# A change to a kernel

A Trainium2 kernel in raw Bass. Each change is traced through the code before it is run; then its result is given, and at the end why.

## The inputs

From the reference program:

~~~python
D_MODEL = 1024
BATCH = 1
SEQ = 1024
DEPTH = 1
DEC_BATCH = 8
DEC_SEQ = 1
PAST_LEN = 8192
PAGE_SIZE = 128
D_MIX = D_MODEL
D_HGRN = D_MIX // 2
D_S5 = D_MIX - D_HGRN
HGRN_HEAD_DIM = 128
HGRN_HEADS = D_HGRN // HGRN_HEAD_DIM
HGRN_CHUNK = 64
S5_GROUP_CH = 16
S5_GROUPS = D_S5 // S5_GROUP_CH
S5_STATE = 64
D_FF = ((8 * D_MODEL // 3 + 127) // 128) * 128
CONV_W = 3
D_IN_PROJ = 4 * D_HGRN + D_S5
ALPHA = (2 * DEPTH) ** 0.25
BETA = (8 * DEPTH) ** -0.25
LN_EPS = 1e-5
RMS_EPS = 1e-6
F_FLOOR = 1e-20
kernel_name = "hymba_hgrn2_s5_convffn_deepnorm_step"
~~~

The reference program's inputs, by name, type and shape:

~~~text
x_prompt: float32 [1, 1024, 1024]
x_sample: float32 [8, 1, 1024]
state_hgrn: float32 [1, 8, 4, 128, 128]
state_s5_re: float32 [1, 8, 32, 64]
state_s5_im: float32 [1, 8, 32, 64]
cache_ffn_conv: float32 [1, 8, 2, 5632]
w_in: float32 [1, 1024, 2560]
hgrn_lb_logits: float32 [1, 512]
hgrn_norm_g: float32 [1, 128]
s5_lambda_re: float32 [1, 32, 64]
s5_lambda_im: float32 [1, 32, 64]
s5_log_dt: float32 [1, 32]
s5_b_re: float32 [1, 32, 64, 16]
s5_b_im: float32 [1, 32, 64, 16]
s5_c_re: float32 [1, 32, 16, 64]
s5_c_im: float32 [1, 32, 16, 64]
s5_d: float32 [1, 512]
w_glu: float32 [1, 512, 512]
w_out: float32 [1, 1024, 1024]
ln1_g: float32 [1, 1024]
ln1_b: float32 [1, 1024]
w_ffn_up: float32 [1, 1024, 5632]
ffn_conv_w: float32 [1, 3, 5632]
ffn_conv_b: float32 [1, 5632]
w_ffn_down: float32 [1, 2816, 1024]
ln2_g: float32 [1, 1024]
ln2_b: float32 [1, 1024]
~~~

## The kernel

This version passes the check below. Parts that the changes do not touch are left out, as marked.

~~~python
import concourse.bass as bass
from concourse import mybir
from contextlib import ExitStack
F32 = mybir.dt.float32
F32R = mybir.dt.float32r
ALU = mybir.AluOpType
ACT = mybir.ActivationFunctionType
P = 128
D = 1024
KD = D // P
TP = 1024
NS = 8
# ... lines 13 to 16 left out
CH = 128
NC = TP // CH
# ... lines 19 to 43 left out
LEVELS = [1, 2, 4, 8, 16, 32, 64]
LAST = [(m, b) for m in range(2) for b in range(NB)] + [(m, b) for b in range(NB) for m in range(2, KD)]
HELD = 2 * NB
ACT_LEVEL = 6
HB = CH // 2
SB = CH // 4
# ... lines 50 to 83 left out
def order():
# ... lines 85 to 180 left out
    values = iter(range(NC + 1))
# ... lines 182 to 199 left out
    for h in range(HEADS):
        for l in range(len(LEVELS) + 1):
            o.append(("level", h, l))
# ... lines 203 to 210 left out
def with_splits(o):
    out, due = [], []
    for s in o:
        out.append(s)
        if s[0] in ("part", "level", "values", "kt", "kv", "o"):
# ... lines 216 to 223 left out
def bank_uses():
# ... lines 225 to 227 left out
    for s in ORDER:
        if s[0] == "level":
# ... lines 230 to 240 left out
    return {name: (i % 2, i // 2) for i, name in enumerate(names)}
# ... lines 242 to 258 left out
def stages():
    out = [("up", j) for j in range(PARTS[0][1])]
    for q, (j0, nk) in enumerate(PARTS[1:]):
# ... lines 262 to 272 left out
HI_COUNT = {w: i + 1 for i, w in enumerate(JOBS)}
LO_COUNT = {w: i + 1 for kinds in (("combo",), ("tile", "down", "last")) for i, w in enumerate(w for w in JOBS if w[0] in kinds)}
SUM_COUNT = {("combo", j, x): len(SUMS) * (j - PLAIN) + i + 1 for j in range(PLAIN, JT) for i, x in enumerate(SUMS)}
# ... lines 276 to 281 left out
def part_of(j):
    return max(q for q, (j0, _) in enumerate(PARTS) if j0 <= j)
# ... lines 284 to 302 left out
    before, user = {}, {}
# ... lines 304 to 312 left out
class Lane:
    def __init__(self, eng, own):
        self.eng, self.own, self.count, self.last = eng, own, {}, None
    def __call__(self, ins, event=None, by=1):
# ... lines 317 to 320 left out
        sem = self.own if event is None else event
        ins.then_inc(sem, by)
        key = id(sem)
        self.count[key] = self.count.get(key, 0) + by
        self.last = (sem, self.count[key])
        return self.last
    def sync(self, token=None):
        token = token or self.last
        if token:
            self.eng.wait_ge(*token)
def layer(nc, xT, w_units, w_v, w_glu, w_out, w_up, w_dn, s5q, s5p, dskip, lbl, normg, lnp, convp, s0, cache_old,
          yT, hp, s5st, cache_new, hs, cache_row0):
    ctx = ExitStack()
    with ctx:
        def sb(name, shape, dt=F32, c=ctx):
            return c.enter_context(nc.sbuf_tensor(name, shape, dt))
        def sem(name):
            return ctx.enter_context(nc.semaphore(name))
        XH, XL = sb("XH", [P, KD, T], F32R), sb("XL", [P, KD, T], F32R)
        raw = [sb(f"raw{i}", [P, KD * P]) for i in range(2)]
        wh = [sb(f"wh{i}", [P, KD * P], F32R) for i in range(2)]
        p0 = ExitStack()
        WS = [sb(f"WS{i}", [P, KD * P], F32, p0) for i in range(2)]
        p0.close()
        wl = [sb(f"wl{i}", [P, KD * P], F32R) for i in range(2)]
        ident = sb("ident", [P, P])
        ones_rms = sb("ones_rms", [P, P])
        ones_ln = sb("ones_ln", [P, P])
        eps_rms, eps_ln = sb("eps_rms", [P, 1]), sb("eps_ln", [P, 1])
        lb, oml, lbt = sb("lb", [P, HEADS]), sb("oml", [P, HEADS]), sb("lbt", [P, 3, HEADS])
# ... lines 351 to 357 stand in the diff
        WVH, WVL = sb("WVH", [P, KD, 512], F32R, pa), sb("WVL", [P, KD, 512], F32R, pa)
        U = sb("U", [P, GC, UC], F32, pa)
        TM = sb("TM", [P, GC, P], F32, pa)
        BT = [sb(f"BT{i}", [P, PR, P], F32, pa) for i in range(2)]
        prm = [sb(f"prm{i}", [P, 320], F32, pa) for i in range(2)]
        lam = sb("lam", [P, 3, G // 2], F32, pa)
        CA = [sb(f"CA{i}", [P, PR, L + 1, 16], F32, pa) for i in range(2)]
        E = sb("E", [P, 2, PR, NL], F32, pa)
        PW = sb("PW", [P, 2, G // 2, L + 1], F32, pa)
        G5 = [sb(f"G5{i}", [P, PR, NL], F32, pa) for i in range(2)]
# ... lines 368 to 373 stand in the diff
        bb = [sb(f"bb{i}", [P, PR, 16], F32, pa) for i in range(2)]
        s5o = sb("s5o", [P, 2, PR, NS + 1], F32, pa)
        ta5, tb5 = sb("ta5", [P, 1024], F32, pa), sb("tb5", [P, 1024], F32, pa)
        WB = [H5[i][:, :, NS + 1:NS + 1 + NL] for i in range(2)]
        pa.close()
        pb = ExitStack()
        def head(i):
            return {"FZ": sb(f"FZ{i}", [P, T], F32, pb), "Q": sb(f"Q{i}", [P, T], F32, pb),
                    "SG": sb(f"SG{i}", [P, T], F32, pb), "K": sb(f"K{i}", [P, T], F32, pb),
                    "QP": sb(f"QP{i}", [P, TP], F32, pb), "DP": sb(f"DP{i}", [P, TP], F32, pb),
                    "SC": sb(f"SC{i}", [P, NC, CH], F32, pb)}
        even = head(0)
        odd = {x: sb(f"{x}1", [P, NC, CH] if x == "SC" else [P, TP if x in ("QP", "DP") else T], F32, pb)
               for x in ("K", "FZ", "DP", "QP", "SC", "Q", "SG")}
# ... lines 388 to 393 stand in the diff
        VB = sb("VB", [P, NS, P], F32, pb)
        ybuf = sb("ybuf", [P, GC * (NS + NL)], F32, pb)
        sgm = sb("sgm", [P, T], F32, pb)
        zb = [x[:, 0:T] for x in (sgm, *st)]
        ys = [x[:, :].rearrange("p (t n) -> p n t", t=L) for x in (*st, ybuf)]
        pb.close()
        ph1.close()
        p2 = ExitStack()
        TR = sb("TR", [P, KD, T], F32R, p2)
        p2.close()
        R = sb("R", [P, KD, T])
        p2 = ExitStack()
        WOR = [sb(f"WOR{m}", [P, KD * P], F32, p2) for m in range(2, KD)]
        p2.close()
        p2 = ExitStack()
        WOL = [sb(f"WOL{m}", [P, KD * P], F32R, p2) for m in range(2, KD)]
        WOH = [sb(f"WOH{m}", [P, KD * P], F32R, p2) for m in range(2, KD)]
        p2.close()
        AH, AL = sb("AH", [P, NK, T], F32R), sb("AL", [P, NK, T], F32R)
        TH = sb("TH", [P, 4, KH, QW], F32R)
        RS = sb("RS", [P, T])
        sqacc = RS[:, 0:2 * CW].rearrange("p (i n) -> p i n", i=2)
        wh += [sb(f"wh{i}", [P, KD * P], F32R) for i in range(2, 4)]
        p2 = ExitStack()
        WS += [sb(f"WS{i}", [P, KD * P], F32, p2) for i in range(2, 4)]
        p2.close()
# ... lines 420 to 427 left out
        oscr = nc.dram_tensor("oscr", [HEADS, P, T], F32).ap()
        rscr = nc.dram_tensor("rscr", [KD, P, T], F32).ap()
        def sems(names):
            return (sem(x) for x in names.split())
        def two(name):
            return [sem(f"{name}{i}") for i in range(2)]
        loaded = two("loaded")
        hi_done, lo_done = sems("hi_done lo_done")
        mm_done = sem("mm_done")
        evac = two("evac")
        fill, free = two("fill"), two("free")
        act_own, dve_own, pool_own = sems("act_own dve_own pool_own")
        small_in, consts, dconsts, lbd, lbe = sems("small_in consts dconsts lbd lbe")
        row_in = [sem(f"row_in{i}") for i in range(KD)]
        w0_in, w0_hi, w0_lo = sems("w0_in w0_hi w0_lo")
        x_hi, x_lo = sems("x_hi x_lo")
        wv_hi, wv_lo, x_used = sems("wv_hi wv_lo x_used")
        st_out = [sem(f"st_out{i}") for i in range(3)]
        prm_in, (lam_in, u_in, t_in) = two("prm_in"), sems("lam_in u_in t_in")
        p_dt, p_e, p_ang, p_sin, wb_ready, ca_ready, k_ready = sems("p_dt p_e p_ang p_sin wb_ready ca_ready k_ready")
        h5_ready, ys_out, s5_full, s5_out = sems("h5_ready ys_out s5_full s5_out")
        fq_in, (sg_in, s0_in, hp_saved, hs_saved) = two("fq_in"), sems("sg_in s0_in hp_saved hs_saved")
# ... lines 450 to 455 stand in the diff
        oa_in = [sem(f"oa_in{i}") for i in range(HEADS - 1)]
        stage_in = [sem(f"stage_in{m}") for m in range(KD - 2)]
        wo_hi, wo_lo, out_done, out_evac = sems("wo_hi wo_lo out_done out_evac")
        acc1, mean1, xc1, sq1, sq1_low, sq_high = sems("acc1 mean1 xc1 sq1 sq1_low sq_high")
        var1, rstd1, t1, x1_hi, x1_lo, y_out = sems("var1 rstd1 t1 x1_hi x1_lo y_out")
        last_done, last_evac = sems("last_done last_evac")
        racc2, mean2, xc2, sq2, sq_used = sems("racc2 mean2 xc2 sq2 sq_used")
        var2, rstd2, t2, y_ready = sems("var2 rstd2 t2 y_ready")
        cp_in, cache_out = two("cp_in"), two("cache_out")
        halo, u_full, h0_ready, conv_done, silu_done = sems("halo u_full h0_ready conv_done silu_done")
        a_ready, a_hi, a_lo, row0_out = sems("a_ready a_hi a_lo row0_out")
        w_hi, c_lo, w_lo, w_sum = sems("w_hi c_lo w_lo w_sum")
        tile_done, group_done, down_done, piece, mix = sems("tile_done group_done down_done piece mix")
        h_full = two("h_full")
        rs_out = [sem(f"rs_out{i}") for i in range(4)]
        down_evac = sem("down_evac")
        r_saved = two("r_saved")
        t_sum, t_hi, t_lo = sems("t_sum t_hi t_lo")
        block = ctx.enter_context(nc.Block())
        def banks(slot):
            return psum[:, 3 * slot:3 * slot + 3, 0:CW]
        v_all = V[:, :, :].rearrange("p c n -> p (c n)")
        xb = [x[:, 0:T] for x in st] + [v_all[:, T * i:T * i + T] for i in range(X_BUFS - 3)]
        half_w = slice(0, KD * P // 2), slice(KD * P // 2, KD * P)
# ... lines 480 to 483 left out
        def filled(name):
            b, k = USES[name]
            return fill[b], k + 1
        def freed(name):
            b, k = USES[name]
            return free[b], k + 1
# ... lines 490 to 495 left out
        def block_of(j):
            return slice(SB * j, SB * j + SB)
        def keys(l):
            return SB - LEVELS[l - 1] if l > 1 else SB
        def blk(b):
            return slice(CW * b, CW * b + CW)
# ... lines 502 to 533 left out
        def quarter(b):
            return slice(QW * b, QW * b + QW)
# ... lines 536 to 567 left out
        def _(sp):
# ... lines 569 to 580 left out
            def load_u(c):
                sp.wait_ge(st_out[c % 3], 16 * (c // 3 + 1))
                if c == 0:
                    sp.wait_ge(consts, 1)
# ... lines 585 to 613 left out
            for step in ORDER:
# ... lines 615 to 632 left out
                elif kind == "s5_y" and step[2] == 2:
                    sp.wait_ge(s5_full, c + 1)
                    sp.dma_start(s5st[c], s5o[:, :, :, :]).then_inc(s5_out, 16)
                    sp.wait_ge(*freed(("s5_y", c, 3)))
                    sp.wait_ge(*freed(("s5_y", c, 2)))
                    sp.dma_start(yscr[c], Ysb[:, :, :].rearrange("p g n -> p (g n)")).then_inc(ys_out, 16)
                elif kind == "hp_load":
                    if c == 0:
                        sp.wait_ge(*filled(("values", NC, "")))
                    elif c >= 2:
                        sp.wait_ge(*filled(("o", c - 2, "s")))
                    for i, dst in enumerate((FZ, Q)):
# ... lines 645 to 654 left out
                elif kind == "values" and c == NC:
                    sp.wait_ge(*freed((kind, c, "")))
# ... lines 657 to 670 left out
                elif kind == "save":
                    sp.wait_ge(sn_ready, c + 1)
                    sp.dma_start(hs[:, c].rearrange("b d e -> d b e"), S0[:, :, :]).then_inc(hs_saved, 16)
                    sp.wait_ge(*freed(("kv", c, 1)))
                    sp.dma_start(hp[c], S_all[:, NC, :]).then_inc(hp_saved, 16)
# ... lines 676 to 813 left out
        def _(act):
# ... lines 815 to 818 left out
            def split_hi(n, count, slot, width):
# ... lines 820 to 822 left out
                me(act.activation(wh[slot][:, 0:width], raw[slot][:, 0:width], ACT.Copy), hi_done)
            def out_hi(m):
                act.wait_ge(stage_in[m - 2], 16)
                act.wait_ge(*freed(("kv", HEADS - 1, 1)))
                me(act.activation(WOH[m - 2][:, :], WOR[m - 2][:, :], ACT.Copy), wo_hi)
            for k in range(KD):
                act.wait_ge(row_in[k], 16)
                me(act.activation(XH[:, k, :], xb[k % X_BUFS], ACT.Copy), x_hi)
                if k == 0:
                    act.wait_ge(w0_in, 16)
                    me(act.activation(wh[0][:, half_w[0]], raw[0][:, half_w[0]], ACT.Copy), w0_hi)
                if k == 1:
                    act.wait_ge(loaded[0], 16)
                    me(act.activation(wh[0][:, half_w[1]], raw[0][:, half_w[1]], ACT.Copy), hi_done)
# ... lines 837 to 840 left out
            def use(name):
                b, k = USES[name]
                act.wait_ge(fill[b], k + 1)
                return psum[:, 6 + b, :], (free[b], k + 1)
            for step in ORDER:
                kind, c = step[0], step[1]
                if kind == "unit":
# ... lines 848 to 851 left out
                    if c < GLU_N:
# ... lines 853 to 864 left out
                        if c < F_N:
                            for b in range(NB):
                                nn = min(CW, TP - b * CW) // L
                                me(act.activation(dst[:, 0:TP].rearrange("p (t n) -> p n t", t=L)[:, 43 * b:43 * b + nn, :],
                                                  psum[:, 3 * s + b, 0:nn * L].rearrange("p (n t) -> p n t", t=L), ACT.Copy))
                            me(act.activation(dst[:, TP:T], psum[:, 3 * s + 2, CW - NS:CW], ACT.Copy), evacuated(c))
# ... lines 871 to 873 left out
                        else:
                            me(act.activation(b3(dst), banks(s), ACT.Copy), evacuated(c))
# ... lines 876 to 887 left out
                elif kind == "zh":
                    act.wait_ge(z_ready, c + 1)
                    me(act.activation(XH[:, HEADS + c, :], zb[c], ACT.Copy), z_hi)
                elif kind == "values":
                    ps, fr = use((kind, c, ""))
                    me(act.activation(V[:, c, :] if c < NC else Vs[:, :], ps[0:P if c < NC else NS, :], ACT.Copy), fr)
                elif kind == "s5_w":
                    for i in (step[2],):
                        ps, fr = use((kind, c, i))
                        me(act.activation(BT[i][:, :, :], ps.rearrange("p (r n) -> p r n", r=PR), ACT.Copy), fr)
                elif kind == "s5_y":
                    if c and step[2] == 0:
                        act.wait_ge(ys_out, 16 * c)
                    for q in (step[2], step[2] + 1):
                        ps, fr = use((kind, c, q))
                        gs = Y_GROUPS[q]
                        me(act.activation(Ysb[:, gs[0]:gs[-1] + 1:2, :], ps[:, 0:len(gs) * (NS + NL)].rearrange(
                            "p (g n) -> p g n", n=NS + NL), ACT.Gelu), fr)
                elif kind == "hp_sig":
                    act.wait_ge(fq_in[c % 2], (32, 32, 64, 48)[c])
                    if c == HEADS - 1:
                        act.wait_ge(*evacuated(DIRECT[0]))
                    fz = FZ[c % 2]
                    held["exp_and_ln"] = False
                    me(act.activation(K[c % 2][:, :], fz[:, :], ACT.Sigmoid, scale=-1.0))
                    me.sync()
                    me(act.activation(fz[:, :], fz[:, :], ACT.Sigmoid), sig_done)
                    if c:
                        act.wait_ge(sg_in, 16 * c)
                        g = SG[(c - 1) % 2]
                        me(act.activation(g[:, :], g[:, :], ACT.Sigmoid), sg_done)
                elif kind == "s0_scale":
                    act.wait_ge(s0_in, 16 * (c + 1))
                    act.wait_ge(qp_ready, c + 1)
                    for b in range(NS):
                        me(act.activation(S0[:, b, :], S0[:, b, :], ACT.Copy, scale=FZ[c % 2][:, TP + b:TP + b + 1]),
                           sf_ready if b == NS - 1 else None)
                elif kind == "level" and step[2] >= ACT_LEVEL:
                    l = step[2]
                    hh = LEVELS[l - 1]
# ... lines 928 to 933 stand in the diff
                elif kind == "kt":
                    if c:
                        act.wait_ge(o_full, NB * c)
                    for b in range(2):
                        ps, fr = use((kind, c, b))
                        me(act.activation(KT[:, 4 * b:4 * b + 4, :], ps.rearrange("p (c n) -> p c n", c=4), ACT.Copy), fr)
                elif kind == "o":
                    if c:
                        act.wait_ge(o_out, 16 * c)
                    for b in range(2):
                        ps, fr = use((kind, c, b))
                        me(act.activation(O[:, 512 * b:512 * b + 512], ps, ACT.Copy), fr)
                    ps, fr = use((kind, c, "s"))
                    me(act.activation(O[:, TP:T], ps[:, 0:NS], ACT.Copy), fr)
                    me.sync()
                    for b in range(NB):
                        me(act.activation(KTQ[:, blk(b)], O[:, blk(b)], ACT.Square), sq_ready)
                    exp_and_ln()
                    held["exp_and_ln"] = True
                elif kind == "ms":
                    b = step[2]
                    if not held["exp_and_ln"]:
                        exp_and_ln()
                        held["exp_and_ln"] = True
                    ps, fr = use(step)
                    me(act.activation(KTQ[:, blk(b)], ps[:, 0:CW], ACT.Ln, bias=eps_rms[:, :]), fr)
                    me.sync()
                    me(act.activation(KTQ[:, blk(b)], KTQ[:, blk(b)], ACT.Exp, scale=-0.5), rms_e)
                elif kind == "gelu":
# ... lines 963 to 965 left out
                    me(act.activation(XH[:, c, 0:TP].rearrange("p (n t) -> p n t", t=L), ys[c][:, NS:NS + NL, :], ACT.Copy))
                    me(act.activation(XH[:, c, TP:T], ys[c][:, 0:NS, 0], ACT.Copy), g_hi)
                elif kind == "mix":
                    act.wait_ge(mm_done, OUT_N)
                    if c < HEADS - 1:
                        act.wait_ge(oa_in[c], 16)
                        me(act.activation(XH[:, c, :], zb[c], ACT.Copy), m_hi)
                    else:
                        b = step[2]
                        act.wait_ge(o_full, NB * c + b + 1)
                        me(act.activation(XH[:, c, blk(b)], O[:, blk(b)], ACT.Copy), m_hi)
                elif kind == "wv":
                    for k in range(KD):
                        act.wait_ge(row_in[k], 32)
                        me(act.activation(WVH[:, k, :], V[:, k, :], ACT.Copy), wv_hi)
# ... lines 981 to 991 left out
            def hi(w):
# ... lines 993 to 1012 left out
                act.activation(dst, src, ACT.Copy).then_inc(w_hi, 1)
            def layer_norm1():
# ... lines 1015 to 1017 left out
                for b in range(NB):
# ... lines 1019 to 1034 left out
                    for m in range(KD):
# ... lines 1036 to 1039 left out
                        me(act.activation(XH[:, m, blk(b)], r, ACT.Copy), x1_hi)
            layer_norm1()
            def evacuate_tile(j, s):
# ... lines 1043 to 1052 left out
                act.activation(b3(ub[s][:, 2:2 + T]), banks(s), ACT.Copy).then_inc(u_full, 1)
                act.activation(b3(hb[s][:, :]), banks(s), ACT.Identity, scale=cp[s][:, 2:3], bias=cp[s][:, 3:4]).then_inc(h_full[s], 1)
            def take(j, name, group, s, b, bank):
                act.wait_ge(group_done, group_count(j, group))
                act.wait_ge(conv_done, 2 * (j - 1) + s + 1)
                act.activation(ubq(s, b), psum[:, bank, 0:QW], ACT.Copy).then_inc(piece, 1)
# ... lines 1059 to 1071 left out
            def gated_hi(j):
# ... lines 1073 to 1076 left out
                act.activation(gated("H", j - PARTS[q][0]), a_row(j), ACT.Copy).then_inc(a_hi, 1)
            def high(x):
# ... lines 1079 to 1081 left out
                act.activation(t_high(x), t_sums(x), ACT.Copy).then_inc(t_hi, 1)
            for s in range(2):
                evacuate_tile(0, s)
            for (kind, j), before, nxt in zip(STAGES[1:], STAGES, STAGES[2:] + [None]):
# ... lines 1086 to 1168 left out
                else:
                    act.wait_ge(group_done, group_count(JT - 1, GROUPS[-1][0]))
                    gated_hi(held_row)
                    for m in range(2, KD):
# ... lines 1173 to 1177 left out
                        act.activation(XH[:, m, 0:n], raw[m % 2][:, 0:n], ACT.Copy).then_inc(w_hi, 1)
# ... lines 1179 to 1200 left out
                                      scale=ln_sb[:, 2, m:m + 1], bias=ln_sb[:, 3, m:m + 1]), y_ready)
            squares(0)
            inverse(0)
            affine(0)
            squares(1)
            inverse(1)
            affine(1)
            act.wait_ge(mean2, NB - 1)
            squares(2)
            inverse(2)
            affine(2)
        @block.gpsimd
        def _(pool):
            me = Lane(pool, pool_own)
            def split_lo(n, slot, width):
                pool.wait_ge(hi_done, n + 1)
                me(pool.tensor_tensor(wl[slot][:, 0:width], raw[slot][:, 0:width], wh[slot][:, 0:width].bitcast(F32), ALU.subtract), lo_done)
            me(pool.memset(ident[:, :], 0.0))
            me.sync()
            me(pool.affine_select(out=ident[:, :], in_=ident[:, :], compare_op=ALU.not_equal, fill=1.0, base=0,
                                  pattern=[[-1, P]], channel_multiplier=1))
# ... lines 1222 to 1241 stand in the diff
                    if c == 0:
                        pool.wait_ge(lo_done, 2)
                    split_lo(c + 2, c % 2, static_source(c + 2)[1] if c + 2 < FFN_N else KD * P)
                elif kind == "hp_a" and step[1:] == (0, 0):
                    pool.wait_ge(ys_out, 16 * HEADS)
# ... lines 1247 to 1252 stand in the diff
                if m > 1:
                    pool.wait_ge(sq1_low, 4 * b + m - 1)
                a = sqacc[:, 0, :]
                pool.tensor_tensor(a, square(KD * b) if m == 1 else a, square(KD * b + m), ALU.add).then_inc(sq1_low, 1)
            for b in range(NB):
                acc = hb[1][:, blk(b)]
                for m in range(1, KD - 1):
                    if m > 1:
                        pool.wait_ge(out_evac, (KD - 2) * b + m - 1)
                        me.sync(summed)
                    elif b == 0:
                        pool.wait_ge(*evacuated(OUT_N))
                        pool.wait_ge(*evacuated(OUT_N + 1))
                    summed = me(pool.tensor_tensor(acc, R[:, 0, blk(b)] if m == 1 else acc, R[:, m, blk(b)], ALU.add),
                                acc1 if m == KD - 2 else None)
                    if b and m == 2:
                        for k in range(1, 5):
                            add_squares_x1(b - 1, k)
            for k in range(1, 5):
                add_squares_x1(NB - 1, k)
            def lo(w):
# ... lines 1274 to 1308 left out
        def _(pe):
            def product(slot, k, xh, xl, b, first, last):
                w_h, w_l = wh[slot][:, k * P:(k + 1) * P], wl[slot][:, k * P:(k + 1) * P]
                for p_, (w, x) in enumerate(((w_h, xh), (w_h, xl), (w_l, xh))):
# ... lines 1313 to 1315 left out
            def products(slot, k, xh, xl, first, last, needs=((), (), ())):
                w_h, w_l = wh[slot][:, k * P:(k + 1) * P], wl[slot][:, k * P:(k + 1) * P]
                for p_, (w, x) in enumerate(((w_h, xh), (w_h, xl), (w_l, xh))):
# ... lines 1319 to 1324 left out
            class Use:
                def __init__(self, name):
# ... lines 1327 to 1329 left out
                    self.ps = psum[:, 6 + self.b, :]
                def done(self, ins):
                    ins.then_inc(fill[self.b], 1)
            def out_rows(i, rows):
                m, b = OUTS[i]
                for k in rows:
                    w_h, w_l = (w[m - 2][:, k * P:(k + 1) * P] for w in (WOH, WOL))
                    for p_, (w, x) in enumerate(((w_h, XH), (w_h, XL), (w_l, XH))):
# ... lines 1338 to 1343 left out
            for step in ORDER:
# ... lines 1345 to 1371 left out
                elif kind == "ahead":
                    pe.wait_ge(*freed(("ms", HEADS - 1, 1)))
                    pe.wait_ge(wo_lo, 1)
                    out_rows(0, AHEAD)
                elif kind == "values":
                    cols = slice(c * P, c * P + P) if c < NC else slice(TP, T)
                    u = Use((kind, c, ""))
                    for k in range(KD):
                        pe.wait_ge(wv_lo, k + 1)
                        for p_, (x, w) in enumerate(((XH, WVH), (XH, WVL), (XL, WVH))):
                            last = nc.tensor.matmul(u.ps[0:P if c < NC else NS, :], x[:, k, cols], w[:, k, :],
                                                    start=(k == 0 and p_ == 0), stop=(k == KD - 1 and p_ == 2))
                    u.done(last)
                elif kind == "s5_k":
                    pe.wait_ge(ca_ready, c + 1)
                    u = [Use((kind, c, q)) for q in range(2)]
                    for r in range(PR):
                        for i in range(2):
                            for q in range(2):
                                lo = SS * q
                                last = nc.tensor.matmul(u[q].ps[0:16, r * P:(r + 1) * P], bb[i][lo:lo + SS, r, :],
# ... lines 1393 to 1396 left out
                elif kind == "s5_w":
                    pe.wait_ge(wb_ready, c + 1)
                    for i in (step[2],):
                        u = Use((kind, c, i))
                        for r in range(PR):
                            last = nc.tensor.transpose(u.ps[:, r * P:(r + 1) * P], WB[i][:, r, :], ident[:, :])
                        u.done(last)
                elif kind == "s5_d":
                    pe.wait_ge(*freed(("s5_w", c, 0)))
                    pe.wait_ge(*freed(("s5_w", c, 1)))
                    pe.wait_ge(u_in, 160 * (c + 1))
                    for q in (step[2],):
                        for i, x in enumerate(("re", "im")):
                            u = Use((kind, c, f"{x}{q}"))
                            for rr in range(2):
                                for gi in range(2):
                                    r = 2 * q + rr
                                    last = nc.tensor.matmul(u.ps[SS * gi:SS * gi + SS, rr * UC:(rr + 1) * UC],
# ... lines 1415 to 1417 left out
                elif kind == "s5_y":
                    pe.wait_ge(h5_ready, c + 1)
                    pe.wait_ge(t_in, 16 * L * (c + 1))
                    for q in (step[2],):
                        u = [Use((kind, c, q + e)) for e in range(2)]
                        for n, pair in enumerate(zip(Y_GROUPS[q], Y_GROUPS[q + 1])):
                            o = [x.ps[:, n * (NS + NL):(n + 1) * (NS + NL)] for x in u]
                            for e, g in enumerate(pair):
                                nc.tensor.matmul(o[e], TM[:, g, :], U[:, g, 0:NS + NL], start=True, stop=False)
                            for i in range(2):
                                for e, g in enumerate(pair):
                                    r, lo = g // 2, SS * e
                                    last = nc.tensor.matmul(o[e], CA[i][lo:lo + SS, r, 1:L + 1, :].rearrange("p t j -> p (t j)"),
                                                            H5[i][lo:lo + SS, r, 0:NS + NL], start=False, stop=(i == 1))
                                    if i == 1 and n == len(Y_GROUPS[q]) - 1:
                                        u[e].done(last)
                elif kind == "level":
# ... lines 1435 to 1439 left out
                    else:
                        pe.wait_ge(lv_ready, len(LEVELS) * c + l - 1)
                    u = Use(step)
                    q2 = lambda a: a.rearrange("p (b two x) -> p b two x", two=2, x=LEVELS[l - 1])[:, :, 1, :]
                    if l == 0:
                        for i in range(NC):
                            for j in range(CH // SB):
                                t = slice(i * CH + SB * j, i * CH + SB * j + SB)
                                last = nc.tensor.matmul(u.ps[block_of(j), i * SB:(i + 1) * SB], K[c % 2][:, t], Q[c % 2][:, t],
                                                        start=True, stop=True)
                    elif l == 1:
                        pairs = neighbours(c).rearrange("p (c j x) -> p c j x", j=CH // SB, x=SB // 2)
                        for j in range(CH // SB):
                            last = nc.tensor.matmul(u.ps[block_of(j), 0:NC * SB // 2].rearrange("p (c x) -> p c x", x=SB // 2),
                                                    ones_rms[:, 0:SB], pairs[:, :, j, :], start=True, stop=True)
                    elif l < ACT_LEVEL:
                        for i in range(NC):
                            for j in range(CH // SB):
                                t = i * CH + SB * j
                                last = nc.tensor.matmul(u.ps[SB * j:SB * j + keys(l), i * SB // 2:(i + 1) * SB // 2].rearrange("p (b x) -> p b x", x=LEVELS[l - 1]),
                                                        K[c % 2][:, t:t + keys(l)], q2(QP[c % 2][:, t:t + SB]), start=True, stop=True)
                    elif l < len(LEVELS):
                        hh = HB // 2
                        for i in range(NC):
                            for j in range(2):
                                t = i * CH + HB * j
                                last = nc.tensor.matmul(u.ps[HB * j:HB * j + hh, i * hh:(i + 1) * hh], K[c % 2][:, t:t + hh],
                                                        QP[c % 2][:, t + hh:t + HB], start=True, stop=True)
                    else:
                        for i in range(NC):
                            last = nc.tensor.matmul(u.ps[0:HB, i * HB:(i + 1) * HB], K[c % 2][:, i * CH:i * CH + HB],
                                                    QP[c % 2][:, i * CH + HB:(i + 1) * CH], start=True, stop=True)
                    u.done(last)
                elif kind == "kt":
                    pe.wait_ge(lv_ready, len(LEVELS) * (c + 1))
                    for b in range(2):
                        u = Use((kind, c, b))
                        for i in range(4):
                            t = slice((4 * b + i) * CH, (4 * b + i + 1) * CH)
                            last = nc.tensor.transpose(u.ps[:, i * CH:(i + 1) * CH], K[c % 2][:, t], ident[:, :])
                        u.done(last)
                elif kind == "kv":
                    for b in range(2):
                        pe.wait_ge(*freed(("kt", c, b)))
                        u = Use((kind, c, b))
                        for i in range(4):
                            last = nc.tensor.matmul(u.ps[:, i * P:(i + 1) * P], KT[:, 4 * b + i, :],
                                                    V[:, 4 * b + i, c * P:(c + 1) * P], start=True, stop=True)
                        u.done(last)
                elif kind == "o":
                    pe.wait_ge(*freed(("level", c, len(LEVELS))))
                    for b in range(2):
                        pe.wait_ge(*freed(("kv", c, b)))
                        u = Use((kind, c, b))
                        for i in range(4):
                            k = 4 * b + i
                            o = u.ps[:, i * CH:(i + 1) * CH]
                            nc.tensor.matmul(o, V[:, k, c * P:(c + 1) * P], SC[c % 2][:, k, :], start=True, stop=False)
                            last = nc.tensor.matmul(o, S_all[:, k, :], QP[c % 2][:, k * CH:(k + 1) * CH], start=False, stop=True)
# ... lines 1499 to 1501 left out
                    for b in range(NS):
                        last = nc.tensor.matmul(u.ps[:, b:b + 1], S0[:, b, :], Q[c % 2][:, TP + b:TP + b + 1], start=True, stop=True)
                    u.done(last)
                elif kind == "ms":
# ... lines 1506 to 1508 left out
                    u.done(nc.tensor.matmul(u.ps[:, 0:CW], ones_rms[:, :], KTQ[:, blk(b)], start=True, stop=True))
# ... lines 1510 to 1539 left out
            for i, (m, b) in enumerate(OUTS):
# ... lines 1541 to 1569 left out
            def three(bank, w, k, xh, xl, start, stop, go_on=False):
                w_h, w_l = w
                for p_, (a, x) in enumerate(((w_h, xh), (w_h, xl), (w_l, xh))):
# ... lines 1573 to 1591 left out
            def quarters(bank, w, k, xh, xl, start, stop, go_on):
                w_h, w_l = w
                for p_, (a, x) in enumerate(((w_h, xh), (w_h, xl), (w_l, xh))):
# ... lines 1595 to 1664 left out
            def group(i, ks):
                m, b = LAST[i]
                bank = LAST_BANKS[i % HELD]
                for k in ks:
                    r = slice(k * P, (k + 1) * P)
                    w_h, w_l = (wh[m][:, r], wl[m][:, r]) if m < 2 else (XH[:, m, r], XL[:, m, r])
                    for p_, (w, x) in enumerate(((w_h, "H"), (w_h, "L"), (w_l, "H"))):
# ... lines 1672 to 1725 left out
        def _(dve):
            me = Lane(dve, dve_own)
            TT, TS, STT = dve.tensor_tensor, dve.tensor_scalar, dve.scalar_tensor_tensor
            def use(name):
                b, k = USES[name]
                dve.wait_ge(fill[b], k + 1)
# ... lines 1732 to 1741 left out
            def powers(A, top):
                m, n = 1, A.shape[2]
                while m < top:
                    w = min(m, top - m)
                    src = A[:, :, :, 1:1 + w]
                    f = [A[:, i, :, m:m + 1].unsqueeze(1).to_broadcast([P, 2, n, w]) for i in range(2)]
# ... lines 1748 to 1804 left out
            for k in range(KD):
# ... lines 1806 to 1810 left out
                if 1 <= k <= 2:
                    dve.wait_ge(hi_done, k)
                    part = half_w[1] if k == 1 else slice(0, KD * P)
# ... lines 1814 to 1824 left out
            def s5_prep(c):
                p5, r4 = prm[c % 2], slice(PR * c, PR * c + PR)
# ... lines 1827 to 1829 left out
                bc = lambda a: a[:, r4].unsqueeze(2).to_broadcast([P, PR, 16])
                t0, t1 = ([x[:, 64 * i:64 * i + 64].rearrange("p (r j) -> p r j", j=16) for i in range(2)] for x in (ta5, tb5))
                for i, (x, y) in enumerate(((bre, bim), (bim, bre))):
                    me(TT(t0[i], x, bc(S(4)), ALU.mult))
                    me(TT(t1[i], y, bc(S(5)), ALU.mult))
                me.sync()
                if c:
                    dve.wait_ge(*filled(("s5_y", c - 1, 3)))
                me(TT(bb[0][:, :, :], t0[0], t1[0], ALU.subtract))
                do(TT(bb[1][:, :, :], t0[1], t1[1], ALU.add))
                bt = lambda a: a.unsqueeze(3).to_broadcast([P, PR, L + 1, 16])
                bj = lambda a: a.unsqueeze(2).to_broadcast([P, PR, L + 1, 16])
                u0, u1 = (x[:, 0:PR * (L + 1) * 16].rearrange("p (r t j) -> p r t j", r=PR, t=L + 1) for x in (ta5, tb5))
                me(TT(u0, bj(cre), bt(PWv[:, 0]), ALU.mult))
                do(TT(u1, bj(cim), bt(PWv[:, 1]), ALU.mult))
                do(TT(CA[0][:, :, :, :], u0, u1, ALU.subtract))
                me(TT(u0, bj(cre), bt(PWv[:, 1]), ALU.mult))
                do(TT(u1, bj(cim), bt(PWv[:, 0]), ALU.mult))
                do(STT(CA[1][:, :, :, :].rearrange("p r t j -> p (r t j)"), ta5[:, 0:PR * (L + 1) * 16], -1.0,
                       tb5[:, 0:PR * (L + 1) * 16], ALU.mult, ALU.subtract), ca_ready)
                bt = lambda a: a.unsqueeze(3).to_broadcast([P, PR, L, 16])
                bj = lambda a: a.unsqueeze(2).to_broadcast([P, PR, L, 16])
# ... lines 1852 to 1857 stand in the diff
                    do(TT(WB[i].rearrange("p r (t j) -> p r t j", j=16), u0, u1, op), wb_ready if i else None)
            def s5_k(c):
                for q in range(2):
                    ps, fr = use(("s5_k", c, q))
                    if c:
                        dve.wait_ge(t_in, 16 * L * c)
                    me(dve.tensor_copy(KS[:, q:GC:2, :], ps[0:16, :].rearrange("p (g n) -> p g n", g=4)), fr)
                    v = KS[:, q:GC:2, 0:16]
                    tv = ta5[0:16, 0:64].rearrange("p (g n) -> p g n", g=4)
                    do(TT(tv, ident[0:16, 0:16].unsqueeze(1).to_broadcast([16, 4, 16]),
                          dk[:, GC * c + q:GC * c + GC:2].unsqueeze(2).to_broadcast([16, 4, 16]), ALU.mult))
                    do(TT(v, v, tv, ALU.add), k_ready)
                r4 = slice(PR * c, PR * c + PR)
                me(dve.tensor_copy(E[:, 0, :, 1], S(23)[:, r4]))
                do(dve.tensor_copy(E[:, 1, :, 1], S(24)[:, r4]))
                powers(E[:, :, :, :], NL - 1)
            def s5_d(c):
                r4 = slice(PR * c, PR * c + PR)
                for q in range(2):
                    (pr, fr), (pi, fi) = use(("s5_d", c, f"re{q}")), use(("s5_d", c, f"im{q}"))
                    vr, vi = (x[:, 0:2 * UC].rearrange("p (r n) -> p r n", r=2) for x in (pr, pi))
                    cs, sn = E[:, 0, 2 * q:2 * q + 2, :], E[:, 1, 2 * q:2 * q + 2, :]
                    x0, x1 = (x[:, 0:2 * NL].rearrange("p (r n) -> p r n", r=2) for x in (ta5, tb5))
                    x2, x3 = (x[:, 512:512 + 2 * NL].rearrange("p (r n) -> p r n", r=2) for x in (ta5, tb5))
                    r2 = slice(2 * q, 2 * q + 2)
# ... lines 1883 to 1887 left out
                    me(dve.tensor_copy(ds_[0][:, r2, :], vr[:, :, NS + NL:UC]), fr)
# ... lines 1889 to 1893 left out
                for i in range(2):
                    for r in range(PR):
                        me(dve.tensor_tensor_scan((ta5, tb5)[i][:, r * NL:(r + 1) * NL], sm[:, 3, PR * c + r:PR * c + r + 1].to_broadcast([P, NL]),
# ... lines 1897 to 1906 left out
                dve.wait_ge(*freed(("s5_w", c, 1)))
                h0 = [prm[c % 2][:, 256 + 32 * i:288 + 32 * i].rearrange("p (r b) -> p r b", b=NS) for i in range(2)]
                me(dve.tensor_copy(H5[0][:, :, 0:NS], h0[0]))
                me(dve.tensor_copy(H5[1][:, :, 0:NS], h0[1]))
                me(TT(H5[0][:, :, NS + 1:HC], G5[0][:, :, :], G5[1][:, :, :], ALU.subtract))
                me(TT(H5[1][:, :, NS + 1:HC], y2, y3, ALU.add), h5_ready)
# ... lines 1913 to 1915 left out
                for i in range(2):
                    me(dve.tensor_copy(s5o[:, i, :, NS:NS + 1], H5[i][:, :, HC - 1:HC]))
                t4 = [x[:, 32 * i:32 * i + 32].rearrange("p (r b) -> p r b", b=NS) for i, x in enumerate((ta5, ta5, ta5, ta5))]
                ar, ai = (PW[:, i, r4, 1:2].to_broadcast([P, PR, NS]) for i in range(2))
# ... lines 1920 to 1930 left out
            def halves(ap, hh):
                v = ap[:, 0:TP].rearrange("p (b two x) -> p b two x", two=2, x=hh)
                return v[:, :, 0, :], v[:, :, 1, :]
            def hp_a(h, stage):
                f = FZ[h % 2]
                if stage == 0:
                    dve.wait_ge(sig_done, h + 1)
                    me(TS(K[h % 2][:, :], K[h % 2][:, :], oml[:, h:h + 1], None, ALU.mult), kf_ready)
                    me(TS(f[:, :], f[:, :], oml[:, h:h + 1], lb[:, h:h + 1], ALU.mult, ALU.add))
                    me.sync()
                    return
                me(TS(f[:, :], f[:, :], F_FLOOR, None, ALU.max))
                me.sync()
                me(TT(QP[h % 2][:, :], f[:, 0:TP], Q[h % 2][:, 0:TP], ALU.mult))
                me.sync()
                k0, q1 = (halves(x[h % 2], 1)[i][:, :, 0] for i, x in enumerate((K, QP)))
                me(STT(neighbours(h), k0, float(P), q1, ALU.mult, ALU.mult), qp_ready)
            def double(h, m):
                d = decay(h, m).rearrange("p (n two) -> p n two", two=2)
                me(TT(decay(h, 2 * m), d[:, :, 0], d[:, :, 1], ALU.mult))
                me.sync()
            def extend(h, hh):
                d = decay(h, hh).rearrange("p (n two) -> p n two", two=2)
                d0, d1 = (d[:, :, i:i + 1].to_broadcast([P, TP // (2 * hh), hh]) for i in range(2))
                k0, q1 = halves(K[h % 2], hh)[0], halves(QP[h % 2], hh)[1]
# ... lines 1956 to 1962 stand in the diff
                    me.sync()
# ... lines 1964 to 1984 stand in the diff
                if h:
                    dve.wait_ge(hp_saved, 16 * h)
                for b in range(2):
                    ps, fr = use(("kv", h, b))
                    for i in range(4):
                        k = 4 * b + i
                        me.sync()
                        me(STT(S_all[:, k + 1, :], S_all[:, k, :], decay(h, CH)[:, k:k + 1], ps[:, i * P:(i + 1) * P], ALU.mult, ALU.add),
                           fr if i == 3 else None)
                me.sync()
            def vb(h):
                dve.wait_ge(sf_ready, h + 1)
                dve.wait_ge(vb_in, 16 * (h + 1))
                for k in range(NS):
                    me(STT(S0[:, k, :], VB[:, k, :], K[h % 2][:, TP + k:TP + k + 1], S0[:, k, :], ALU.mult, ALU.add),
                       sn_ready if k == NS - 1 else None)
            def fin(h, b):
                dve.wait_ge(rms_e, NB * h + b + 1)
                me(TT(O[:, blk(b)], O[:, blk(b)], KTQ[:, blk(b)], ALU.mult))
                me.sync()
                if h < HEADS - 1:
                    dve.wait_ge(sg_done, h + 1)
# ... lines 2007 to 2022 left out
            for step in ORDER:
# ... lines 2024 to 2043 left out
                elif kind == "level":
                    if first_level:
                        dve.wait_ge(consts, 2)
                        first_level = False
                    level(c, step[2])
# ... lines 2049 to 2116 left out
            for i, (m, b) in enumerate(OUTS):
# ... lines 2118 to 2321 left out
            for i, (m, b) in enumerate(LAST):
# ... lines 2323 to 2392 left out
~~~

## The check

Each version is built for the chip and then run in the instruction-level simulator with its race detector on. The run must end, and the outputs must be finite and agree with the reference within bounds. A version can fail by a data race, a semaphore race, a deadlock, NaN or inf, wrong values, a read of memory that it has not written, or a refusal by the build. The simulator fills memory that was never written with NaN and refuses most reads of bytes that still belong to an earlier tile.

## Change 1, to the kernel above

~~~diff
--- before.py
+++ after.py
@@ -351,7 +351,7 @@
         ng, ln_sb = sb("ng", [P, 1]), sb("ln_sb", [P, 4, KD])
         psum = ctx.enter_context(nc.psum_tensor("psum", [P, 8, 512], F32))
         ph1 = ExitStack()
-        masks = sb("masks", [P, len(LEVELS) + 1, P], mybir.dt.int8, ph1)
+        masks = sb("masks", [P, ACT_LEVEL, SB], mybir.dt.int8, ph1)
         V, Vs = sb("V", [P, NC, 512], F32, ph1), sb("Vs", [NS, 512], F32, ph1)
         st = [sb(f"st{i}", [P, GC * (NS + NL)], F32, ph1) for i in range(3)]
         pa = ExitStack()
@@ -368,6 +368,9 @@
         H5 = [sb(f"H5{i}", [P, PR, HC], F32, pa) for i in range(2)]
         ds_ = [sb(f"ds{i}", [P, PR, NS], F32, pa) for i in range(2)]
         KS = sb("KS", [16, GC, P], F32, pa)
+        pm = ExitStack()
+        wide_masks = sb("wide_masks", [P, ACT_LEVEL, P], mybir.dt.int8, pm)
+        pm.close()
         Ysb = sb("Ysb", [P, GC, NS + NL], F32, pa)
         dk = sb("dk", [16, G], F32, pa)
         sm = sb("sm", [P, 28, G // 2], F32, pa)
@@ -388,6 +391,7 @@
         FZ, Q, SG, K, QP, DP, SC = ([even[x], odd[x]] for x in ("FZ", "Q", "SG", "K", "QP", "DP", "SC"))
         KTQ = sb("KTQ", [P, T], F32, pb)
         KT = KTQ[:, 0:TP].rearrange("p (c n) -> p c n", c=NC)
+        DG = sb("DG", [P, NC, SB], F32, pb)
         S_all = sb("S_all", [P, NC + 1, P], F32, pb)
         S0 = sb("S0", [P, NS, P], F32, pb)
         O = sb("O", [P, T], F32, pb)
@@ -450,6 +454,7 @@
         sig_done, sg_done, kf_ready, qp_ready, lv_ready = sems("sig_done sg_done kf_ready qp_ready lv_ready")
         sf_ready, sq_ready, rms_e, o_full, o_out = sems("sf_ready sq_ready rms_e o_full o_out")
         vs_out, vb_in, sn_ready = sems("vs_out vb_in sn_ready")
+        dg_used = sem("dg_used")
         y_in = [sem(f"y_in{i}") for i in range(HEADS)]
         g_hi, g_lo = sems("g_hi g_lo")
         z_ready, z_hi, z_lo, m_hi, m_lo = sems("z_ready z_hi z_lo m_hi m_lo")
@@ -928,6 +933,11 @@
                     ps, fr = use(step)
                     act.wait_ge(lv_ready, len(LEVELS) * c + l)
                     sc = SC[c % 2]
+                    if l == ACT_LEVEL:
+                        act.wait_ge(*freed(("level", c, ACT_LEVEL - 1)))
+                        for j in range(CH // SB):
+                            k = block_of(j)
+                            me(act.activation(sc[k, :, k], DG[k, :, :], ACT.Copy), dg_used if j == CH // SB - 1 else None)
                     x = ps[:, 0:NC * hh].rearrange("p (c x) -> p c x", x=hh)
                     for k in range(0, CH, 2 * hh):
                         me(act.activation(sc[k:k + hh, :, k + hh:k + 2 * hh], x[k:k + hh], ACT.Copy), fr if k + 2 * hh == CH else None)
@@ -1222,20 +1232,21 @@
             me(pool.memset(U[:, :, :], 0.0))
             me(pool.memset(TM[:, :, :], 0.0))
             me(pool.memset(H5[0][:, :, :], 0.0))
-            me(pool.memset(H5[1][:, :, :], 0.0), consts)
-            me(pool.memset(masks[:, :, :], 0.0))
+            me(pool.memset(H5[1][:, :, :], 0.0))
+            me(pool.memset(wide_masks[:, :, :], 0.0))
             me.sync()
-            me(pool.affine_select(out=masks[:, 0, :], in_=masks[:, 0, :], compare_op=ALU.not_equal, fill=1.0, base=0,
+            me(pool.affine_select(out=wide_masks[:, 0, :], in_=wide_masks[:, 0, :], compare_op=ALU.not_equal, fill=1.0, base=0,
                                   pattern=[[-1, P]], channel_multiplier=1))
-            for l, hh in enumerate(LEVELS):
-                v = masks[:, l + 1, :].rearrange("p (b two x) -> p b two x", two=2, x=hh)[:, :, 1, :]
+            for l, hh in enumerate(LEVELS[:ACT_LEVEL - 1]):
+                v = wide_masks[:, l + 1, :].rearrange("p (b two x) -> p b two x", two=2, x=hh)[:, :, 1, :]
                 me(pool.memset(v, 1.0))
                 me.sync()
                 me(pool.affine_select(out=v, in_=v, compare_op=ALU.is_ge, fill=0.0, base=0,
                                       pattern=[[-2 * hh, P // (2 * hh)], [0, hh]], channel_multiplier=1))
                 me.sync()
                 me(pool.affine_select(out=v, in_=v, compare_op=ALU.is_ge, fill=0.0, base=hh - 1,
-                                      pattern=[[2 * hh, P // (2 * hh)], [0, hh]], channel_multiplier=-1))
+                                      pattern=[[2 * hh, P // (2 * hh)], [0, hh]], channel_multiplier=-1),
+                   consts if l == ACT_LEVEL - 2 else None)
             for step in ORDER:
                 kind, c = step[0], step[1]
                 if kind == "unit" and c + 2 < LO_BEGIN:
@@ -1247,6 +1258,7 @@
                     pool.wait_ge(s5_out, 16 * HEADS)
                     me(pool.memset(SC[0][:, :, :], 0.0))
                     me(pool.memset(SC[1][:, :, :], 0.0))
+                    me(pool.memset(DG[:, :, :], 0.0))
                     me(pool.memset(S_all[:, 0, :], 0.0), consts)
             def add_squares_x1(b, m):
                 pool.wait_ge(sq1, KD * b + m + 1)
@@ -1852,6 +1864,8 @@
                 u0, u1 = (x[:, 0:PR * L * 16].rearrange("p (r t j) -> p r t j", r=PR, t=L) for x in (ta5, tb5))
                 if c == 0:
                     dve.wait_ge(consts, 1)
+                    for j in range(CH // SB):
+                        me(dve.tensor_copy(masks[block_of(j), :, :], wide_masks[block_of(j), :, block_of(j)]))
                 for i, op in ((0, ALU.subtract), (1, ALU.add)):
                     me(TT(u0, bj(bb[i][:, :, :]), bt(PWv[:, 0, :, 0:L]), ALU.mult))
                     do(TT(u1, bj(bb[1 - i][:, :, :]), bt(PWv[:, 1, :, 0:L]), ALU.mult))
@@ -1956,7 +1970,6 @@
                 me(TT(k0, k0, d1, ALU.mult))
                 me(TT(q1, q1, d0, ALU.mult), lv_ready)
             def level(h, l):
-                sc = SC[h % 2]
                 if l >= ACT_LEVEL:
                     dve.wait_ge(*filled(("level", h, l)))
                     extend(h, LEVELS[l - 1])
@@ -1964,21 +1977,18 @@
                     double(h, LEVELS[l - 1])
                     return
                 ps, fr = use(("level", h, l))
-                nb = CH // SB
                 if l == 0:
-                    for j in range(nb):
-                        k = block_of(j)
-                        me(dve.copy_predicated(sc[k, :, k], masks[k, 0:1, k].to_broadcast([SB, NC, SB]),
-                                               ps[k, 0:NC * SB].rearrange("p (c n) -> p c n", c=NC)), fr if j == nb - 1 else None)
+                    if h:
+                        dve.wait_ge(dg_used, h)
+                    me(dve.copy_predicated(DG[:, :, :], masks[:, 0:1, :].to_broadcast([P, NC, SB]),
+                                           ps[:, 0:NC * SB].rearrange("p (c n) -> p c n", c=NC)), fr)
                     me.sync()
                     return
-                hh, n = LEVELS[l - 1], keys(l)
+                hh = LEVELS[l - 1]
                 extend(h, hh)
                 half2 = lambda a: a.rearrange("p c (b two x) -> p c b two x", two=2, x=hh)[:, :, :, 1, :]
-                for j in range(nb):
-                    k = slice(SB * j, SB * j + n)
-                    me(dve.copy_predicated(half2(sc[k, :, block_of(j)]), half2(masks[k, l:l + 1, block_of(j)]).to_broadcast([n, NC, SB // (2 * hh), hh]),
-                                           ps[k, 0:NC * SB // 2].rearrange("p (c b x) -> p c b x", c=NC, x=hh)), fr if j == nb - 1 else None)
+                me(dve.copy_predicated(half2(DG[:, :, :]), half2(masks[:, l:l + 1, :]).to_broadcast([P, NC, SB // (2 * hh), hh]),
+                                       ps[:, 0:NC * SB // 2].rearrange("p (c b x) -> p c b x", c=NC, x=hh)), fr)
                 me.sync()
                 double(h, hh)
             def kv(h):
~~~

### Trace

1. The hunks, in order.
 - `masks` shrinks from [P,8,128] to [P,6,32] int8 (1024 to 192 bytes).
 - `wide_masks` [P,6,128] int8 is allocated and released after `KS`, so `Ysb` and later buffers overlay it.
 - `DG` [P,8,32] F32 (1024 bytes) enters `pb` after `KTQ`.
 - Semaphore `dg_used` is new.
 - ACT at level 6 copies four `DG` blocks into `SC`.
 - Pool builds only levels 0..5 in `wide_masks`, and the first `consts` increment moves to the last `affine_select`.
 - Pool zeroes `DG`.
 - DVE packs `masks` in `s5_prep(0)`.
 - DVE levels 0..5 become one 128-partition `copy_predicated` each into `DG`.

2. Does `consts` at 1 still cover everything? The increment sits on `l == ACT_LEVEL - 2`, l=4, the last of `LEVELS[:5]`. The `me.sync()` lines before it wait for the pool_own count, which includes the `U`, `TM` and `H5` memsets and all earlier selects. Slices written are 0 and 1..5. Total increments stay two: here and at `S_all[:, 0, :]`. The waits for 1 and 2 keep their meaning.

3. Packing: `masks[block_of(j), :, :]` from `wide_masks[block_of(j), :, block_of(j)]` is [32,6,32] both sides, starting at partitions 0, 32, 64, 96. It follows `dve.wait_ge(consts, 1)`. Every byte of `masks` gets written. The selects for hh=1..16 never leave a 32-block, so the packed diagonal blocks hold the full pattern.

4. When is `wide_masks` overwritten? Its 768 bytes sit at the start of `Ysb` (GC=8, 136 columns, 4352 bytes), well short of `dk` and `sm`. ACT writes `Ysb` in `s5_y` only after PE, which waits for `h5_ready`. DVE raises that long after the packing copies, with own-semaphore syncs between. Ordered.

5. Level 0 on DVE: PE writes `u.ps[block_of(j), i*SB:(i+1)*SB]`, all 128 rows by 256 columns. The read is 256 columns of all rows, and the mask broadcasts [P,1,32] to [P,8,32]. Shapes agree.

6. Levels 2..5: PE writes only `keys(l)` rows per block: 30, 28, 24, 16. The new instruction reads all 32. Is that never-written PSUM? The bank's previous uses include `values`, c=0..7, with [0:P] by 512 columns, alternating over both banks if consecutive; `s5_w` and `kv` also fill 512 columns. So rows 30 and 31 hold finite older data. `first_mm` clears bits, not data, as the Trainium skill's PSUM page states, so the bytes remain readable. Their earlier writes precede this use on PE, whose fill DVE waits for.

7. Do those stale rows reach `DG`? For l=2, hh=2, the last group is 28..31: keys 28, 29 are selected for queries 30, 31; keys 30, 31 have mask 0. For l=5, hh=16, keys 16..31 have mask 0. No stale value is stored.

8. Shapes at l=5: `half2(DG)` is [P,8,1,16], the mask [P,1,1,16] broadcasts, PSUM gives 8*16=128 columns. At l=1: [P,8,16,1] against 128 columns. All operands start at partition 0, and DVE takes one PSUM input.

9. Across heads, does `DG` carry old values? Level 0 rewrites the diagonal and levels 1..5 the rest of each upper triangle. The lower part stays at Pool's zero. The memset precedes `consts` at 2, which DVE awaits before its first level.

10. `DG` WAR: head 1 level 0 waits `dg_used` 1, raised by the j=3 copy of head 0. The j=0..2 copies are earlier in ACT's strict FIFO. Head 3 waits 3. ACT's level 6 of head h-1 needs only DVE and PE work that stands before level (h,0), so no cycle forms.

11. `DG` RAW: ACT waits `*freed(("level", c, ACT_LEVEL - 1))`, raised by DVE's level-5 copy; levels 0..4 were each followed by `me.sync()`. `SC` blocks [k,:,k] are disjoint from level 6 ([0:32] to 32:64, [64:96] to 96:128) and level 7 (0:64 to 64:128). PE's `o` waits for the level-7 release, after these copies on ACT. For reuse of `SC[c % 2]`, ACT itself evacuated `o` of head c-2, whose fill follows PE's reads.

12. Space. XH, XL, raw, wh and wl take 90624 bytes; ident and ones 1536; small tensors about 350 with 32-byte padding. `ph1` holds 192+16384+2048+13056=31680. `pb` is: head 0 28800, odd 28800, KTQ 4128, DG 1024, S_all 4608, S0 4096, O 4128, VB 4096, ybuf 4352, sgm 4128, total 88160. The sum is about 212350, under the limit of about 208 KiB. Growth over the passing version is 192 bytes.

13. Moved overlays with phase 2: the `ph1` part before `pb` drops from 32512 to 31680, so everything from `R` on shifts 832 bytes relative to `pb`. WOR0 now covers pb 1344..5440 (FZ0, Q0), before 512..4608 (same pair). WOH0 is 25920..30016 (SC0, K1), before 25088..29184, same. WOH5 is 46400..50496 (SC1, Q1), before 45568..49664, same. R5 meets st0 and st1 in both; R7 meets st2 and FZ0 in both. No new pair arises among these.

14. Moved overlays of `pb` on `pa`: `DG` (61728..62752) lies on the end of G5 and start of H5[0]. Pool's waits for `ys_out` and `s5_out`, both 16*HEADS, cover those readers. `S_all` row 0 now lies on H5[0], covered equally. `S0` moves to 67360..71456 while `Ysb` starts near 71008, a new overlap of about 450 bytes. Is the first `S0` load ordered after the last `yscr` store? The load's lines are left out, so this stays open. `VB` formerly lay on `Ysb`, but its load lines are also out of sight.

15. Weighing: semaphores, masks, shapes, stale rows and space close. The riskiest new access is the 128-row PSUM read of partly written banks, closed by full-bank `values` and `s5_w` uses and zero masks. The residual risk is the `S0` load against `Ysb`, which would be a data race; nothing printed shows it. The forecast is a pass.

Verdict before the run: it passes the check (chance of passing: 75 in 100).

### Result

The version passed the check. It also gave the right result on a Trainium2 chip.

## Why change 1 passed

A near version failed with a data race:

~~~text
RaceCondition: Serialization hazard (Pool instruction with Q7 core 0 reading SBUF partitions 32-47 then Pool instruction with Q7 core 2 reading SBUF partitions 32-47): the earlier instruction is Pool instruction #30 and engine Pool is only synchronized with Pool instructions through #28 when the current instruction issues; two Q7 cores both reading, or both writing, the same 16 SBUF partitions at the same time can corrupt data and hang the Pool engine (seen on trn2 hardware). Make the Pool engine wait for the earlier instruction's completion before it issues the current one.
Earlier instruction:
[cut]
~~~

From that version to this one:

~~~diff
--- before.py
+++ after.py
@@ -1246,9 +1246,6 @@
                 me.sync()
                 me(pool.affine_select(out=v, in_=v, compare_op=ALU.is_ge, fill=0.0, base=hh - 1,
-                                      pattern=[[2 * hh, P // (2 * hh)], [0, hh]], channel_multiplier=-1))
-            me.sync()
-            for j in range(CH // SB):
-                k = block_of(j)
-                me(pool.tensor_copy(masks[k, :, :], wide_masks[k, :, k]), consts if j == CH // SB - 1 else None)
+                                      pattern=[[2 * hh, P // (2 * hh)], [0, hh]], channel_multiplier=-1),
+                   consts if l == ACT_LEVEL - 2 else None)
             for step in ORDER:
                 kind, c = step[0], step[1]
@@ -1868,4 +1865,6 @@
                 if c == 0:
                     dve.wait_ge(consts, 1)
+                    for j in range(CH // SB):
+                        me(dve.tensor_copy(masks[block_of(j), :, :], wide_masks[block_of(j), :, block_of(j)]))
                 for i, op in ((0, ALU.subtract), (1, ALU.add)):
                     me(TT(u0, bj(bb[i][:, :, :]), bt(PWv[:, 0, :, 0:L]), ALU.mult))
~~~

The packing of `masks` could most easily have broken. It needs four copies, starting at partitions 0, 32, 64 and 96.

The near version issued them as `pool.tensor_copy(masks[k, :, :], wide_masks[k, :, k])` with no `me.sync()` between or after. The message states the rule, and the Q7 cores are counted from the operand's start partition, so core 0 reads 32-47 in the j=1 copy, while core 2 reads 32-47 in an instruction starting at partition 0. #28 is likely the last `affine_select`, which the removed `me.sync()` waited for. #30 is the j=1 copy, the only printed Pool instruction that starts at partition 32. The later one is likely the first `split_lo`'s 128-partition `tensor_tensor`. The waits before it are for `lo_done` at 2 and for `hi_done`, and neither is a wait for the Pool copies.

This version issues `dve.tensor_copy(masks[block_of(j), :, :], wide_masks[block_of(j), :, block_of(j)])` instead. The Vector engine has no Q7 cores and runs its partitions in lockstep. The printed Pool compute instructions all start at partition 0, so core k keeps the same partitions even without a wait before `split_lo`. `dve.wait_ge(consts, 1)` orders the copies after the last `affine_select`, which now raises `consts`. The `h5_ready` wait on PE, ahead of the `s5_y` evacuation, keeps `Ysb` from overwriting `wide_masks` early.

The trace in hindsight. Steps 2 to 4 decided it: `consts` still covers the mask build, the copies follow it on DVE, and `Ysb` is written later. 

The trace wrote down the starts 0, 32, 64 and 96 but never asked what they would mean on Pool, nor whether the Pool instructions after the unsynced last select keep the same cores. That is the near version's fault.

Step 6 assumes how `values` alternates over the banks, step 10 rests on a partly printed `ORDER`, and step 13's "No new pair arises" leaves out `AH` and later buffers, whose `NK` is not printed. Step 14's doubt over `S0` against `Ysb`, and step 6's stale rows, are settled for the simulator by its pass; the chip run shows only a right result.

To carry over. When block copies starting at partitions 32, 64 or 96 are put on Pool, count the Q7 cores from each start partition and look for a Pool wait before the next instruction with another start. When such copies move to the Vector engine, check instead the semaphore that orders them after Pool's writes.
